# A change to a kernel

A Trainium2 kernel in Tile. Each change is traced through the code before it is run; then its result is given, and at the end why.

## The inputs

From the reference program:

~~~python
D_MODEL = 1024
BATCH = 1
SEQ = 512
DEPTH = 1
CHUNK = 64
HEAD_DIM = 64
N_BRANCH = 4
BRANCH_WIDTH = D_MODEL // N_BRANCH
CONV_WIDTH = 3
SC_WIDTH = BRANCH_WIDTH
SB_HEADS = BRANCH_WIDTH // HEAD_DIM
SB_WIDTH = SB_HEADS * HEAD_DIM
SB_BLOCK = 128
RW_HEADS = BRANCH_WIDTH // HEAD_DIM
RW_WIDTH = RW_HEADS * HEAD_DIM
RW_DECAY_LORA = 64
RW_A_LORA = 64
RW_GATE_LORA = 128
RW_GN_EPS = 64e-5
RW_DECAY_SCALE = math.exp(-0.5)
SG_GROUPS = 4
SG_WIDTH = BRANCH_WIDTH
SG_GROUP_WIDTH = SG_WIDTH // SG_GROUPS
SG_CHUNK = 128
D_FF = ((8 * D_MODEL // 3 + 127) // 128) * 128
RMS_EPS = 1e-6
LN_EPS = 1e-5
SC_OFF = 0
SB_OFF = SC_OFF + 3 * SC_WIDTH
RW_OFF = SB_OFF + 3 * SB_WIDTH
RW_COLS = 3 * RW_WIDTH + RW_DECAY_LORA + RW_A_LORA + RW_GATE_LORA
SG_OFF = RW_OFF + RW_COLS
GATE_OFF = SG_OFF + 2 * SG_WIDTH
IN_COLS = GATE_OFF + N_BRANCH * D_MODEL
kernel_name = "hybrid_gated_parallel_streaming_encoder"
~~~

The reference program's inputs, by name, type and shape:

~~~text
x: float32 [1, 512, 1024]
mix_norm_g: float32 [1, 1024]
w_in: float32 [1, 1024, 7168]
gate_b: float32 [1, 4096]
sc_conv_w: float32 [1, 3, 256]
sc_out: float32 [1, 256, 1024]
sb_out: float32 [1, 256, 1024]
rw_mu: float32 [1, 1024]
rw_w0: float32 [1, 256]
rw_w2: float32 [1, 64, 256]
rw_a0: float32 [1, 256]
rw_a2: float32 [1, 64, 256]
rw_g2: float32 [1, 128, 256]
rw_k_k: float32 [1, 256]
rw_k_a: float32 [1, 256]
rw_r_k: float32 [1, 4, 64]
rw_gn_g: float32 [1, 256]
rw_gn_b: float32 [1, 256]
rw_out: float32 [1, 256, 1024]
sg_ln_g: float32 [1, 256]
sg_ln_b: float32 [1, 256]
sg_w: float32 [1, 4, 128, 128]
sg_b: float32 [1, 4, 128]
sg_out: float32 [1, 256, 1024]
w_o: float32 [1, 1024, 1024]
ffn_norm_g: float32 [1, 1024]
w_up: float32 [1, 1024, 5632]
ffn_conv_w: float32 [1, 3, 5632]
w_down: float32 [1, 2816, 1024]
final_norm_g: float32 [1024]
~~~

## The kernel

This version passes the check below. Parts that the changes do not touch are left out, as marked.

~~~python
import math
from contextlib import ExitStack
import concourse.bass as bass
import concourse.tile as tile
from concourse import mybir
from concourse.masks import make_identity
from concourse._compat import with_exitstack
F32 = mybir.dt.float32
F32R = mybir.dt.float32r
AF = mybir.ActivationFunctionType
ALU = mybir.AluOpType
AX = mybir.AxisListType
P = 128
T = 512
D = 1024
NT = T // P
KT = D // P
DFF = 2816
FT = DFF // P
RMS_EPS = 1e-6
LN_EPS = 1e-5
GN_EPS = 64e-5
DECAY = math.exp(-0.5)
NEG = -1.0e30
NRA, NWA = 4, 7
NWB = 9
NACT = 8
YA, YB, YC, YD, YE, YF, YG, YH = 6, 16, 32, 20, 15, 5, 11, 3
Y1 = 3
YS = 2
WN = 19
WN2 = 5
ND = 3
FN = 4
NWARM = 12
WO = 10
LAST = ((0, 512), (512, 768), (768, 1024))
FC = 384
# ... lines 39 to 47 left out
):
    nc = tc.nc
    vec, act, pe, pool, sp = nc.vector, nc.scalar, nc.tensor, nc.gpsimd, nc.sync
    const = ctx.enter_context(tc.tile_pool(name="const", bufs=1))
    wA = ctx.enter_context(tc.tile_pool(name="wA", bufs=1))
    hpool = ctx.enter_context(tc.tile_pool(name="hpool", bufs=1))
    psum = ctx.enter_context(tc.tile_pool(name="psum", bufs=4, space=bass.MemoryType.PSUM))
    small = ctx.enter_context(tc.tile_pool(name="small", bufs=4))
    dram = ctx.enter_context(tc.tile_pool(name="dram", bufs=1, space=bass.MemoryType.DRAM))
    def open_pool(name, side="left"):
        st = ExitStack()
        p = st.enter_context(tc.tile_pool(name=name, bufs=1, side=side, reuse_waits="tile"))
        return p, st
    def bank(tag="mm"):
        return psum.tile([P, 512], F32, tag=tag, name=tag, bufs=4)
    npool, nst = open_pool("npool", "right")
    one = npool.tile([1, P], F32, name="one")
    vec.memset(one, 1.0)
    ones_f = npool.tile([P, P], F32, name="ones_f")
    vec.memset(ones_f, 1.0)
    g_row = npool.tile([KT, P], F32, name="g_row")
    eps = const.tile([P, 1], F32, name="eps")
# ... lines 70 to 72 left out
    def load_x(tt):
        xx = npool.tile([P, D], F32, tag="x0", name="x0", bufs=4)
        sp.dma_start(out=xx, in_=x[0, tt * P:(tt + 1) * P, :])
        x0.append(xx)
# ... lines 77 to 79 left out
    ident = const.tile([P, P], F32, name="ident")
    make_identity(nc, ident)
    def split(src, hi, lo, eng=vec):
        act.copy(hi, src)
        eng.tensor_tensor(out=lo, in0=src, in1=hi.bitcast(F32), op=ALU.subtract)
    wslots = [(wA, NRA, NWA)] * NWA
    n_piece = [0]
    def load_piece(k, parts):
        wp_, nr, nh = wslots[n_piece[0] % len(wslots)]
        n_piece[0] += 1
        raw = wp_.tile([P, 512], F32, tag="raw", name="raw", bufs=nr)
        hi = wp_.tile([P, 512], F32R, tag="whi", name="whi", bufs=nh)
        lo = wp_.tile([P, 512], F32R, tag="wlo", name="wlo", bufs=nh)
        rv = raw.rearrange("p (k c) -> p k c", k=k)
        for (sl, src) in parts:
            sp.dma_start(out=rv[:, :, sl], in_=src)
        return (raw, hi, lo), (hi.rearrange("p (k c) -> p k c", k=k), lo.rearrange("p (k c) -> p k c", k=k))
    def piece(k, parts):
        raw_hi_lo, hl = load_piece(k, parts)
        split(*raw_hi_lo)
        return hl
    def rows_of(w):
        return w.rearrange("(k p) c -> p k c", p=P)
    w_in_v = rows_of(w_in[0])
    w_up_v = rows_of(w_up[0])
    def col_unit(w, *cols, get=piece):
        n = 256 // len(cols)
        return [get(2, [(slice(n * i, n * i + n), w[:, 2 * h:2 * h + 2, c:c + n]) for i, c in enumerate(cols)]) for h in range(w.shape[1] // 2)]
    def row_unit(w, i):
        return [piece(1, [(slice(0, 512), w[:, i:i + 1, 512 * h:512 * h + 512])]) for h in range(2)]
    threads = {}
    def spawn(thread, gen):
        threads.setdefault(thread, []).append([gen, 0])
    def step(thread):
        while threads.get(thread):
            it = threads[thread][0]
            if it[1] > 0:
                it[1] -= 1
                return
            try:
                it[1] = (next(it[0]) or 1) - 1
                return
            except StopIteration:
                threads[thread].pop(0)
    def tick():
        for thread in list(threads):
            step(thread)
    def finish(thread, steps=None):
        while threads.get(thread) and steps != 0:
            threads[thread][0][1] = 0
            step(thread)
            steps = None if steps is None else steps - 1
    def mm3(ps, sh, sl, mh, ml, first, last):
        pe.matmul(ps, lhsT=sh, rhs=mh, start=first, stop=False)
        pe.matmul(ps, lhsT=sh, rhs=ml, start=False, stop=False)
        pe.matmul(ps, lhsT=sl, rhs=mh, start=False, stop=last)
        tick()
    hH = hpool.tile([P, KT, T], F32R, tag="hH", name="hH")
    hL = hpool.tile([P, KT, T], F32R, tag="hL", name="hL")
    def half_of(hf):
        return slice(512 * hf, 512 * hf + 512)
    def norm_sums(ss, xs, sq, hf):
        act.activation(out=sq[:, half_of(hf)], in_=xs[:, half_of(hf)], func=AF.Square, accum_out=ss[:, hf:hf + 1])
    def norm_factor(ss):
        s1 = small.tile([P, 1], F32, tag="s1", name="s1")
        vec.tensor_tensor(out=s1, in0=ss[:, 0:1], in1=ss[:, 1:2], op=ALU.add)
        rt = small.tile([P, 1], F32, tag="rt", name="rt")
        act.activation(out=rt, in_=s1, func=AF.Sqrt, scale=1.0 / D, bias=eps)
        rs = small.tile([P, 1], F32, tag="rs", name="rs")
        vec.reciprocal(out=rs, in_=rt)
        return rs
    def norm_start(np_, bufs=2):
        return (small.tile([P, 4], F32, tag="ss", name="ss"), np_.tile([P, D], F32, tag="sq", name="sq", bufs=1), np_.tile([P, D], F32, tag="xn", name="xn", bufs=bufs))
    def norm_to_h(np_, xs, gb, st, tt, early, wait=1, tag="mm"):
        ss, sq, xn = st
        rs = norm_factor(ss)
        if early:
            dg = np_.tile([P, P], F32, tag="diag", name="diag", bufs=2)
# ... lines 158 to 172 left out
    def gain(xn, xs, gb, hf):
        vec.tensor_tensor(out=xn[:, half_of(hf)], in0=xs[:, half_of(hf)], in1=gb[hf], op=ALU.mult)
# ... lines 175 to 179 left out
    gT_mix = npool.tile([P, KT, 1], F32, name="gT_mix")
    mix_rs, mix_pt = {}, {}
    def mix_stats(tt):
        ss, sq, _ = norm_start(npool)
        for hf in range(2):
            norm_sums(ss, x0[tt], sq, hf)
        mix_rs[tt] = norm_factor(ss)
    def mix_gain(tt, half):
        hf_ = npool.tile([P, 4, P], F32, tag="hf", name="hf", bufs=4)
        vec.tensor_tensor(out=hf_, in0=mix_pt[tt, half].rearrange("p (k t) -> p k t", k=4),
                          in1=gT_mix[:, half * 4:half * 4 + 4, :].broadcast_to([P, 4, P]), op=ALU.mult)
        return hf_, hH[:, half * 4:half * 4 + 4, tt * P:(tt + 1) * P], hL[:, half * 4:half * 4 + 4, tt * P:(tt + 1) * P]
# ... lines 192 to 200 left out
    stackA = npool.tile([P, P], F32, name="stackA")
    pool.memset(stackA, 0.0)
    r0 = 0
    def row_load(nm, src, n):
        nonlocal r0
        rows[nm] = r0
        sp.dma_start(out=stackA[r0:r0 + n, :], in_=src)
        r0 += n
# ... lines 209 to 222 left out
    stackB = npool.tile([P, P], F32, name="stackB")
    sp.dma_start(out=stackB, in_=fcw[0:P])
    with tc.manual_schedule(engines={mybir.EngineType.PE, mybir.EngineType.Activation, mybir.EngineType.DVE}):
        for tt in range(2):
            mix_stats(tt)
            dg = npool.tile([P, P], F32, tag="diag", name="diag", bufs=2)
# ... lines 229 to 242 left out
        split(*first[3][0], pool)
        vec.tensor_tensor(out=s0[2], in0=s0[0], in1=s0[1].bitcast(F32), op=ALU.subtract)
        split(*s1)
        s0, s1 = mix_gain(0, 1), mix_gain(1, 1)
        split(*s0)
        split(*s1)
        for tt in range(2, 4):
            mix_stats(tt)
            mix_xn[tt] = npool.tile([P, D], F32, tag="xn", name="xn", bufs=2)
            act.mul(mix_xn[tt], x0[tt], mix_rs[tt])
    def mix_rest():
        yield WN
        for tt in range(2, 4):
            for half in range(2):
                mix_pt[tt, half] = pt = bank("wk")
                for k in range(4):
                    ks = slice((half * 4 + k) * P, (half * 4 + k + 1) * P)
                    pe.transpose(out=pt[:, k * P:(k + 1) * P], in_=mix_xn[tt][:, ks], identity=ident)
                split(*mix_gain(tt, half))
            yield WN2
# ... lines 263 to 265 left out
    vecs = const.tile([P, 2 * P], F32, name="vecs")
    def col(nm, i):
        j = rows[nm] + i
        return vecs[:, j:j + 1]
    def ffc(k, i):
        r = k * 2 * FT + i
        return vecs[:, P + r:P + r + 1] if r < P else col("ffc", r - P)
    def turn_vectors():
        pv = bank("wk")
        pe.transpose(out=pv[:, 0:P], in_=stackA, identity=ident)
        pe.transpose(out=pv[:, P:2 * P], in_=stackB, identity=ident)
        vec.tensor_copy(vecs, pv[:, 0:2 * P])
        yield 2
    def gemm2(u):
        ps = [bank(), bank()]
        for ci, kt in [(ci, kt) for h in range(4) for ci in range(2) for kt in range(2 * h, 2 * h + 2)]:
            hi, lo = u[kt // 2]
            cs = slice(ci * P, (ci + 1) * P)
            mm3(ps[ci], hi[:, kt % 2, cs], lo[:, kt % 2, cs], hH[:, kt, :], hL[:, kt, :], kt == 0, kt == KT - 1)
        return ps
    def gemm2_halves(units, between):
        ps = [[bank(), bank()] for _ in units]
        for t2_ in range(2):
            t_ = slice(256 * t2_, 256 * t2_ + 256)
            for u, pu in zip(units, ps):
                for ci, kt in [(ci, kt) for h in range(4) for ci in range(2) for kt in range(2 * h, 2 * h + 2)]:
                    hi, lo = u[kt // 2]
                    cs = slice(ci * P, (ci + 1) * P)
                    mm3(pu[ci][:, t_], hi[:, kt % 2, cs], lo[:, kt % 2, cs], hH[:, kt, t_], hL[:, kt, t_], kt == 0, kt == KT - 1)
            if t2_ == 0:
                between()
        return ps
    ypool, yst = open_pool("ypool")
    yH, yL = {}, {}
    def y_split(br, j, src):
        tg, nb = {"a": ("yab", 2), "b": ("yab", 2), "c": ("yc", 2), "d": ("yd", 2)}[br]
        y = ypool.tile([P, 2, T], F32R, tag=tg, name="y", bufs=nb)
        yH[br, j], yL[br, j] = y[:, 0, :], y[:, 1, :]
        split(src, yH[br, j], yL[br, j])
    def mixed(ps, mi, nm, bufs=1):
        zs = rp.tile([P, T + 1], F32, tag="zs", name="zs", bufs=2)
        pool.memset(zs[:, 0:1], 0.0)
        act.copy(zs[:, 1:T + 1], ps)
        d = rp.tile([P, T], F32, tag="zd", name="zd")
        vec.tensor_tensor(out=d, in0=zs[:, 0:T], in1=zs[:, 1:T + 1], op=ALU.subtract)
        zm = rp.tile([P, T], F32, tag=nm, name=nm, bufs=bufs)
        vec.scalar_tensor_tensor(out=zm, in0=d, scalar=col("mu", mi), in1=zs[:, 1:T + 1], op0=ALU.mult, op1=ALU.add)
        return zm
    def c8(ap):
        return ap.rearrange("p (c t) -> p c t", t=64)
    def c42(ap):
        return ap.rearrange("p (q e t) -> p q e t", e=2, t=64)
    UB = [64, 0]
    AC = [0, 64]
    RC = [64, 0]
    scr = [dram.tile([8 * P, 16], F32, tag=f"scr{j}", name="scr") for j in range(2)]
    scr2 = [dram.tile([2, 8 * P, 16], F32, tag=f"scr2{j}", name="scr2") for j in range(2)]
    stage = [0]
    def rwkv_half(j, lora, xg, zk, zr, zv):
# ... lines 325 to 327 left out
        def t2(tag, nm=None, bufs=1):
            return (rt if tag in ("u0", "bo", "gT") else rp).tile([P, T], F32, tag=tag, name=nm or tag, bufs=bufs)
        def inst(tag, nm):
            return (rt if tag in ("u0", "abT") else rp).tile([P, 8, 64], F32, tag=tag, name=nm)
        def parts_of(src):
            qH = rp.tile([P, T], F32R, tag="tJ", name="qH")
            qL = rp.tile([P, T], F32R, tag="qL", name="qL")
            split(src, qH, qL)
            def head_sum(ps):
                for n, q_ in enumerate((qH, qL)):
                    pe.matmul(ps, lhsT=hones_r, rhs=q_, start=n == 0, stop=n == 1)
            return head_sum
# ... lines 340 to 350 left out
        vec.tensor_tensor_scan(out=cs, data0=scan_m.rearrange("p c t -> p (c t)"), data1=sg, initial=0.0, op0=ALU.mult, op1=ALU.add)
# ... lines 352 to 360 left out
        vec.tensor_scalar(out=ssm, in0=pss, scalar1=1e-24, scalar2=None, op0=ALU.max)
        wp = rp.tile([P, 8, 65], F32, tag="wp", name="wp", bufs=2)
# ... lines 363 to 369 left out
        k2 = t2("tK", "k2")
        vec.tensor_scalar(out=k2, in0=aa, scalar1=1.0, scalar2=col("k_a", j), op0=ALU.subtract, op1=ALU.mult)
        vec.scalar_tensor_tensor(out=k2, in0=k2, scalar=1.0, in1=zk, op0=ALU.add, op1=ALU.mult)
        rk = t2("tI", "rk")
        vec.scalar_tensor_tensor(out=rk, in0=zr, scalar=col("r_k", j), in1=k2, op0=ALU.mult, op1=ALU.mult)
# ... lines 375 to 379 left out
        vec.scalar_tensor_tensor(out=t1, in0=y0, scalar=-0.5, in1=ssm, op0=ALU.mult, op1=ALU.mult)
        vec.tensor_tensor(out=t1, in0=t1, in1=y0, op=ALU.mult)
        kkn = t2("tJ", "kkn")
        vec.scalar_tensor_tensor(out=kkn, in0=zk, scalar=col("k_k", j), in1=y0, op0=ALU.mult, op1=ALU.mult)
        vec.scalar_tensor_tensor(out=kkn, in0=t1, scalar=1.5, in1=kkn, op0=ALU.add, op1=ALU.mult)
        while j == 1 and stage[0] < 2:
            yield 1
        var = rp.tile([P, 4, 6, 64], F32, tag="var", name="var")
        act.copy(var[:, :, 0:6:5, :], c42(zv))
        w8 = wp.rearrange("p (q e) t -> p q e t", e=2)
        vec.tensor_tensor(out=var[:, :, 2:4, :], in0=c42(zr), in1=w8[:, :, :, 1:65], op=ALU.mult)
        vec.tensor_tensor(out=var[:, :, 1:5:3, :], in0=c42(kkn), in1=w8[:, :, :, 0:64], op=ALU.mult)
        kbt = rp.tile([P, 4, 4, 64], F32, tag="kbt", name="kbt")
        vec.tensor_tensor(out=kbt[:, :, 0:4:3, :], in0=c42(k2), in1=c42(wm), op=ALU.mult)
        vec.scalar_tensor_tensor(out=kkn, in0=kkn, scalar=-1.0, in1=aa, op0=ALU.mult, op1=ALU.mult)
        vec.tensor_tensor(out=kbt[:, :, 1:3, :], in0=c42(kkn), in1=c42(wm), op=ALU.mult)
        bo = t2("bo", bufs=2)
        vec.tensor_tensor(out=bo, in0=pb, in1=zv, op=ALU.mult)
        yield YB
        MT = rp.tile([P, 2, 2, 4, P], F32, tag="MT", name="MT")
        VAt = rp.tile([P, 8, 2, 64], F32, tag="VAt", name="VAt")
        KBx = rp.tile([P, 8, 2, 64], F32, tag="KBx", name="KBx")
        for hp in range(2):
# ... lines 403 to 412 left out
        dg = rp.tile([P, 8, 4, 16], F32, tag="tI", name="dg")
# ... lines 414 to 417 left out
        dc = rp.tile([P, 8, 16], F32, tag="dc", name="dc")
        vec.tensor_reduce(out=dc, in_=dg.rearrange("p i b c -> p i c b"), axis=AX.X, op=ALU.add)
# ... lines 420 to 433 left out
        ib = rp.tile([64, 4, 16, 16], F32, tag="kbt", name="ib")
# ... lines 435 to 444 left out
        Dc = rp.tile([P, 2, 8, 16], F32, tag="dc", name="Dc")
        for m in range(2):
            sp.dma_start(out=Dc[:, m], in_=scr2[j][m].rearrange("(i r) c -> r i c", i=8))
        Dm = rp.tile([P, 2, 8, 64], F32, tag="Dm", name="Dm")
# ... lines 449 to 452 left out
        def all_inst(fn):
            ps = bank("wk")
            for i in range(8):
                hp, q = divmod(i, 4)
                for e in range(2):
                    us = slice(UB[e], UB[e] + 64)
                    lt, rh = fn(i, hp, q, e, us)
                    pe.matmul(ps[us, i * 64:i * 64 + 64], lhsT=lt, rhs=rh, start=True, stop=True)
            return ps.rearrange("p (i c) -> p i c", i=8)
        def f_akv(i, hp, q, e, us):
            vs = slice(64 - us.start, P - us.start)
            return MT[vs, e, hp, q, AC[e]:AC[e] + 64], VAt[vs, 2 * q + e, hp, :]
# ... lines 465 to 471 left out
        vec.tensor_tensor(out=T32, in0=all_inst(lambda i, hp, q, e, us: (Dm[us, 1, i, :], P1[us, i, :])), in1=Dm[:, 0], op=ALU.add)
        TT = inst("tI", "TT")
        vec.tensor_tensor(out=TT, in0=all_inst(lambda i, hp, q, e, us: (P1[us, i, :], Dm[us, 1, i, :])), in1=Dm[:, 1], op=ALU.add)
        yield Y1
        P2 = rp.tile([P, 8, 32], F32, tag="P2", name="P2")
# ... lines 477 to 511 left out
        py = [bank("wk"), bank("wk")]
        def out_y(c, S):
            q, e = divmod(c, 2)
            for hp in range(2):
                ks = slice(64 * hp, 64 * hp + 64)
                oy = py[hp][64 * e:64 * e + 64, q * 64:q * 64 + 64]
                if c > 0:
                    pe.matmul(oy, lhsT=var[ks, q, 2 + e, :], rhs=S[ks, :], start=True, stop=False)
                pe.matmul(oy, lhsT=MT[:, e, hp, q, RC[e]:RC[e] + 64], rhs=VAt[:, c, hp, :], start=(c == 0), stop=True)
        for c in range(8):
# ... lines 522 to 526 left out
            else:
# ... lines 528 to 532 left out
                if c < 7:
                    Sw = rp.tile([P, 64], F32, tag="Sw", name="Sw", bufs=2)
                    vec.tensor_scalar(out=Sw, in0=S_prev, scalar1=wc, scalar2=None, op0=ALU.mult)
            yield YS
            if c < 7:
# ... lines 538 to 540 left out
                S_new = rp.tile([P, 64], F32, tag="S", name="S", bufs=3)
# ... lines 542 to 551 left out
        for hp in range(2):
            act.copy(Yt[:, hp:8:2, :], c8(py[hp])[:, 0:4, :])
        mean = small.tile([P, 8, 1], F32, tag="gmean", name="gmean")
        vec.tensor_reduce(out=mean, in_=Yt, axis=AX.X, op=ALU.add)
        vec.tensor_scalar(out=mean, in0=mean, scalar1=1.0 / 64, scalar2=None, op0=ALU.mult)
        vec.tensor_tensor(out=Yt, in0=Yt, in1=mean.broadcast_to([P, 8, 64]), op=ALU.subtract)
        ysq = inst("u0", "ysq")
        act.activation(out=ysq, in_=Yt, func=AF.Square)
        var_ = small.tile([P, 8, 1], F32, tag="gvar", name="gvar")
        vec.tensor_reduce(out=var_, in_=ysq, axis=AX.X, op=ALU.add)
        vec.tensor_scalar(out=var_, in0=var_, scalar1=1.0 / 64, scalar2=GN_EPS, op0=ALU.mult, op1=ALU.add)
        act.activation(out=var_, in_=var_, func=AF.Sqrt)
        rs = small.tile([P, 8, 1], F32, tag="grs", name="grs")
        vec.reciprocal(out=rs, in_=var_)
        vec.tensor_tensor(out=Yt, in0=Yt, in1=rs.broadcast_to([P, 8, 64]), op=ALU.mult)
        yield YD
        pt = bank("wk")
        for q in range(4):
            pe.transpose(out=pt[:, q * P:(q + 1) * P], in_=Yt[:, 2 * q:2 * q + 2, :].rearrange("p h n -> p (h n)"), identity=ident)
        yc = t2("u0", "yc")
        act.activation(out=yc, in_=pt, func=AF.Identity, scale=col("gn_g", j), bias=col("gn_b", j))
        vec.tensor_tensor(out=yc, in0=yc, in1=bo, op=ALU.add)
        vec.tensor_tensor(out=yc, in0=yc, in1=gT, op=ALU.mult)
        y_split("c", j, yc)
    pz, pz2 = gemm2_halves([u_first, u_second], lambda: (finish("norm"), spawn("norm", turn_vectors())))
    finish("norm")
    tri_f = npool.tile([P, P], F32, name="tri_f")
    pool.memset(tri_f, -1.0)
    pool.affine_select(out=tri_f, in_=tri_f, pattern=[[-1, P]], compare_op=ALU.is_ge, fill=0.0, base=0, channel_multiplier=1)
    neg_f = npool.tile([P, P], F32, name="neg_f")
    pool.memset(neg_f, NEG)
    pool.affine_select(out=neg_f, in_=neg_f, pattern=[[-1, P]], compare_op=ALU.is_ge, fill=0.0, base=0, channel_multiplier=1)
    tri_r = const.tile([P, P], F32R, name="tri_r")
    pool.tensor_copy(tri_r, tri_f)
    neg_r = const.tile([P, P], F32R, name="neg_r")
    pool.tensor_copy(neg_r, neg_f)
    mones_f = npool.tile([P, P], F32, name="mones_f")
    vec.memset(mones_f, -1.0)
    mones_r = const.tile([P, P], F32R, name="mones_r")
    vec.tensor_copy(mones_r, mones_f)
    ident_r = const.tile([P, P], F32R, name="ident_r")
    pool.tensor_copy(ident_r, ident)
    hones = npool.tile([P, P], F32, name="hones")
    vec.memset(hones, 0.0)
    vec.memset(hones[0:64, 0:64], 1.0)
    vec.memset(hones[64:P, 64:P], 1.0)
    hones_r = const.tile([P, P], F32R, name="hones_r")
    vec.tensor_copy(hones_r, hones)
    cmask = const.tile([P, 2, P], F32, name="cmask")
    pool.memset(cmask, 1.0)
    for hb in (0, 64):
        for par in (0, 1):
            ac, rc = (0, 64) if par == 0 else (64, 0)
            va = cmask[hb:hb + 64, par, ac:ac + 64]
            pool.affine_select(out=va, in_=va, pattern=[[1, 64]], compare_op=ALU.is_gt, fill=0.0, base=0, channel_multiplier=-1)
            vr = cmask[hb:hb + 64, par, rc:rc + 64]
            pool.affine_select(out=vr, in_=vr, pattern=[[1, 64]], compare_op=ALU.is_ge, fill=0.0, base=0, channel_multiplier=-1)
    omask = const.tile([P, 64], F32, name="omask")
    pool.memset(omask, 0.0)
    for b in range(4):
        v = omask[32 * b:32 * b + 32, 32 * (b % 2) + 16:32 * (b % 2) + 32]
        pool.memset(v, 1.0)
        pool.affine_select(out=v, in_=v, pattern=[[0, 16]], compare_op=ALU.is_gt, fill=0.0, base=16, channel_multiplier=-1)
    dmask = const.tile([P, 64], F32, name="dmask")
    pool.memset(dmask, 1.0)
    for b in range(2):
        v = dmask[64 * b:64 * b + 64, :].rearrange("p (b c) -> p b c", b=4)
        pool.affine_select(out=v, in_=v, pattern=[[-16, 4], [0, 16]], compare_op=ALU.is_ge, fill=0.0, base=0, channel_multiplier=1)
        pool.affine_select(out=v, in_=v, pattern=[[16, 4], [0, 16]], compare_op=ALU.is_ge, fill=0.0, base=15, channel_multiplier=-1)
    scan_m = const.tile([P, 8, 64], F32, name="scan_m")
    pool.memset(scan_m, 1.0)
    pool.memset(scan_m[:, :, 0:1], 0.0)
    nst.close()
    rt, rtst = open_pool("rt", "right")
    rp, rst = open_pool("rp", "right")
    w2a2 = rp.tile([P, 256], F32, name="w2a2")
    act.dma_start(out=w2a2[0:64, :], in_=rw_w2[0])
    act.dma_start(out=w2a2[64:P, :], in_=rw_a2[0])
    g2 = rp.tile([P, 256], F32, name="g2")
    act.dma_start(out=g2, in_=rw_g2[0])
    lora, xg = mixed(pz[0], 6, "lora"), mixed(pz[1], 7, "xg")
    act.activation(out=lora[0:64, :], in_=lora[0:64, :], func=AF.Tanh)
    act.activation(out=xg, in_=xg, func=AF.Sigmoid)
    zk0, zr0 = mixed(pz2[0], 2, "zk"), mixed(pz2[1], 0, "zr")
    pz = gemm2(col_unit(w_in_v, RW0 + 512))
    zv0, zv1 = mixed(pz[0], 4, "zv", 2), mixed(pz[1], 5, "zv", 2)
    spawn("rw", rwkv_half(0, lora, xg, zk0, zr0, zv0))
    tmp, tst = open_pool("tmp")
    pss2 = gemm2(col_unit(w_in_v, SC0))
    bg = []
    for j in range(2):
        ps = pss2[j]
        b_ = tmp.tile([P, T], F32, tag="scb", name="scb", bufs=2)
        act.copy(b_, ps)
        bg.append(b_)
    pss2 = gemm2(col_unit(w_in_v, SC0 + 256))
    cg = []
    for j in range(2):
        ps = pss2[j]
        c_ = tmp.tile([P, T], F32, tag="scc", name="scc", bufs=2)
        act.copy(c_, ps)
        cg.append(c_)
    pss2 = gemm2(col_unit(w_in_v, SC0 + 512))
    for j in range(2):
        ps = pss2[j]
        cx = tmp.tile([P, T], F32, tag="scx", name="scx", bufs=2)
        vec.tensor_tensor(out=cx, in0=ps, in1=cg[j], op=ALU.mult)
        ca = cg[j]
        act.activation(out=ca, in_=cx, func=AF.Copy, scale=col("sc", 4 + j))
        vec.scalar_tensor_tensor(out=ca[:, 1:T], in0=cx[:, 0:T - 1], scalar=col("sc", 2 + j), in1=ca[:, 1:T], op0=ALU.mult, op1=ALU.add)
        vec.scalar_tensor_tensor(out=ca[:, 2:T], in0=cx[:, 0:T - 2], scalar=col("sc", j), in1=ca[:, 2:T], op0=ALU.mult, op1=ALU.add)
        vec.tensor_tensor(out=ca, in0=ca, in1=bg[j], op=ALU.mult)
        y_split("a", j, ca)
    tst.close()
    gp, gst = open_pool("gp")
    lngb = gp.tile([P, 2, 256], F32, name="lngb")
    sp.dma_start(out=lngb[:, 0, :], in_=sg_ln_g.broadcast_to([P, 256]))
    sp.dma_start(out=lngb[:, 1, :], in_=sg_ln_b.broadcast_to([P, 256]))
    ws = gp.tile([P, 4, P], F32, name="ws")
    pool.dma_start(out=ws, in_=sg_w[0].rearrange("g t s -> t g s"))
    pool.affine_select(out=ws, in_=ws, pattern=[[0, 4], [-1, P]], compare_op=ALU.is_ge, fill=0.0, base=0, channel_multiplier=1)
    wsT = gp.tile([P, 4, P], F32, name="wsT")
    psg = [bank() for _ in range(NT)]
    for kt in range(KT):
        hi, lo = piece(1, [(slice(0, 512), w_in_v[:, kt:kt + 1, SG0:SG0 + 512])])
        for tt in range(NT):
            t_ = slice(tt * P, (tt + 1) * P)
            mm3(psg[tt], hH[:, kt, t_], hL[:, kt, t_], hi[:, 0, :], lo[:, 0, :], kt == 0, kt == KT - 1)
    uv = gp.tile([P, NT, 512], F32, name="uv")
    mv = gp.tile([P, NT, 2], F32, name="mv")
    for tt in range(NT):
        ps = psg[tt]
        act.activation(out=uv[:, tt, :], in_=ps, func=AF.Gelu_apprx_tanh)
        st = small.tile([P, 6], F32, tag="bst", name="bst")
        vec.bn_stats(out=st, in_=uv[:, tt, 256:512])
        vec.bn_aggr(out=mv[:, tt, :], in_=st)
    def sg_tail():
        pt = bank("wk")
        for g in range(4):
            pe.transpose(out=pt[:, g * P:(g + 1) * P], in_=ws[:, g, :], identity=ident)
        vec.tensor_copy(wsT, pt.rearrange("p (g t) -> p g t", g=4))
        rstd = gp.tile([P, NT, 1], F32, name="lrstd")
        vec.tensor_scalar(out=rstd, in0=mv[:, :, 1:2], scalar1=LN_EPS, scalar2=None, op0=ALU.add)
        act.activation(out=rstd, in_=rstd, func=AF.Sqrt)
        rst2 = gp.tile([P, NT, 1], F32, name="lrst2")
        vec.reciprocal(out=rst2, in_=rstd)
        for tt in range(NT):
            vn = uv[:, tt, 256:512]
            vec.tensor_scalar(out=vn, in0=vn, scalar1=mv[:, tt, 0:1], scalar2=rst2[:, tt, :], op0=ALU.subtract, op1=ALU.mult)
            vec.tensor_tensor(out=vn, in0=vn, in1=lngb[:, 0, :], op=ALU.mult)
            vec.tensor_tensor(out=vn, in0=vn, in1=lngb[:, 1, :], op=ALU.add)
        yield YG
        for g in range(4):
            pm = bank("wk")
            gs = slice(64 * g, 64 * g + 64)
            pe.matmul(pm[:, 0:256], lhsT=wsT[:, g, :], rhs=uv[:, :, 256 + 64 * g:320 + 64 * g], start=True, stop=True)
            vec.scalar_tensor_tensor(out=uv[:, :, gs], in0=pm[:, 0:256].rearrange("p (n c) -> p n c", n=4), scalar=col("sg_b", g),
                                     in1=uv[:, :, gs], op0=ALU.add, op1=ALU.mult)
        yield YH
        for j in range(2):
            pt = bank("wk")
            for tt in range(NT):
                pe.transpose(out=pt[:, tt * P:(tt + 1) * P], in_=uv[:, tt, j * P:(j + 1) * P], identity=ident)
            y_split("d", j, pt)
    spawn("sg", sg_tail())
    step("sg")
    pz = gemm2(col_unit(w_in_v, RW0 + 256 + P, RW0 + P))
    zk1, zr1 = mixed(pz[0], 3, "zk"), mixed(pz[1], 1, "zr")
    spawn("rw1", rwkv_half(1, lora, xg, zk1, zr1, zv1))
    finish("sg")
    gst.close()
    mpool, mst = open_pool("mpool")
    mg = mpool.tile([P, KT, T], F32, name="mg")
    outs = {"a": sc_out, "b": sb_out, "c": rw_out, "d": sg_out}
    def gates(br, first, last, dds=range(4)):
        bi = "abcd".index(br)
        for dd in dds:
            ug = col_unit(w_in_v, GATE0 + bi * D + dd * 256)
            (uo,) = col_unit(rows_of(outs[br][0]), dd * 256)
            pgate = gemm2(ug)
            for ci in range(2):
                d = 2 * dd + ci
                gt = mpool.tile([P, T], F32, tag="gate", name="gate", bufs=2)
                act.activation(out=gt, in_=pgate[ci], func=AF.Sigmoid, bias=col("gate_b", bi * 8 + d))
                pb = bank()
                for k in range(2):
                    cs = slice(ci * P, (ci + 1) * P)
                    mm3(pb, uo[0][:, k, cs], uo[1][:, k, cs], yH[br, k], yL[br, k], k == 0, k == 1)
                if first:
                    vec.tensor_tensor(out=mg[:, d, :], in0=pb, in1=gt, op=ALU.mult)
                else:
                    vec.tensor_tensor(out=gt, in0=pb, in1=gt, op=ALU.mult)
                    vec.tensor_tensor(out=mg[:, d, :], in0=mg[:, d, :], in1=gt, op=ALU.add)
                if last:
                    split(mg[:, d, :], mgH[:, d, :], mgL[:, d, :])
    gates("a", True, False)
    gates("d", False, False, range(ND))
    finish("rw")
    while stage[0] < 4:
        finish("rw1", 1)
    rst.close()
    apool, ast = open_pool("apool", "right")
    HS = [slice(0, 64), slice(64, P)]
    qS, qL, kS, vS = [], [], [], []
    def lo_of(out, src, hi):
        vec.tensor_tensor(out=out, in0=src, in1=hi.bitcast(F32), op=ALU.subtract)
    pss2 = gemm2(col_unit(w_in_v, SB0))
    for j in range(2):
        ps = pss2[j]
        qs = apool.tile([P, 2, T], F32R, tag="qS", name="qS", bufs=2)
        ql = apool.tile([P, T], F32R, tag="qL", name="qL", bufs=2)
        for hp in range(2):
            own, oth = HS[hp], HS[1 - hp]
            act.mul(qs[own, hp, :], ps[own, :], 0.125)
            act.mul(qs[oth, hp, :], ps[own, :], 0.125)
            vec.scalar_tensor_tensor(out=ql[own, :], in0=ps[own, :], scalar=0.125, in1=qs[own, hp, :].bitcast(F32), op0=ALU.mult, op1=ALU.subtract)
        qS.append(qs)
        qL.append(ql)
    pss2 = gemm2(col_unit(w_in_v, SB0 + 256))
    for j in range(2):
        ps = pss2[j]
        ks = apool.tile([P, 2, T], F32R, tag="kS", name="kS", bufs=2)
        for hp in range(2):
            own, oth = HS[hp], HS[1 - hp]
            act.copy(ks[own, hp, :], ps[own, :])
            lo_of(ks[oth, hp, :], ps[own, :], ks[own, hp, :])
        kS.append(ks)
    pss2 = gemm2(col_unit(w_in_v, SB0 + 512))
    for j in range(2):
        ps = pss2[j]
        v = apool.tile([P, T], F32, tag="vT", name="vT", bufs=2)
        act.copy(v, ps)
        pt = bank("wk")
        for s in range(4):
            pe.transpose(out=pt[:, s * P:(s + 1) * P], in_=v[:, s * P:(s + 1) * P], identity=ident)
        vs = apool.tile([P, 2, NT, P], F32R, tag="vS", name="vS", bufs=2)
        for hp in range(2):
            own, oth = HS[hp], HS[1 - hp]
            src = pt.rearrange("p (s c) -> p s c", s=4)[:, :, own]
            act.copy(vs[:, hp, :, own], src)
            lo_of(vs[:, hp, :, oth], src, vs[:, hp, :, own])
        vS.append(vs)
    OFF = [0, 512, 1024, 896]
    W = [512, 384, 256, 128]
    def attention():
        for j in range(2):
            yt = apool.tile([P, T], F32, tag="yt", name="yt", bufs=2)
            for hp in range(2):
                own, oth = HS[hp], HS[1 - hp]
                zb = [bank("wk"), bank("wk"), bank("wk")]
                def zreg(si, t0=0):
                    b, o = divmod(OFF[si], 512)
                    return zb[b][:, o + t0:o + W[si]]
                for si in range(4):
                    pe.matmul(zreg(si), lhsT=kS[j][:, hp, si * P:(si + 1) * P], rhs=qS[j][:, hp, si * P:T], start=(si != 3), stop=False)
                    pe.matmul(zreg(si), lhsT=kS[j][own, hp, si * P:(si + 1) * P], rhs=qL[j][own, si * P:T], start=False, stop=False)
                    pe.matmul(zreg(si)[:, 0:P], lhsT=ident_r, rhs=neg_r, start=False, stop=(si != 1))
                yield Y1
                az = apool.tile([P, 1280], F32, tag="az", name="az", bufs=2)
                spH = apool.tile([P, 1280], F32R, tag="spH", name="spH", bufs=2)
                spL = apool.tile([P, 1280], F32R, tag="spL", name="spL", bufs=2)
                BR = [(0, 512, 512), (512, 1024, 512), (1024, 1280, 256)]
                for b, (a, e, w) in enumerate(BR):
                    act.activation(out=az[:, a:e], in_=zb[b][:, 0:w], func=AF.Abs)
                act.activation(out=az, in_=az, func=AF.Exp, scale=-1.0)
                act.activation(out=az, in_=az, func=AF.Ln, bias=1.0)
                for b, (a, e, w) in enumerate(BR):
                    vec.scalar_tensor_tensor(out=az[:, a:e], in0=zb[b][:, 0:w], scalar=0.0, in1=az[:, a:e], op0=ALU.max, op1=ALU.add)
                split(az, spH, spL)
                yield YE
                for si in range(4):
                    for sj in range(si, 4):
                        lt = tri_r if sj == si else mones_r
                        reg = zreg(si, (sj - si) * P)
                        for n, s_ in enumerate((spH, spL)):
                            pe.matmul(reg, lhsT=lt, rhs=s_[:, OFF[sj]:OFF[sj] + W[sj]], start=False, stop=(sj == 3 and n == 1), skip_group_check=True)
                aH = apool.tile([P, 1280], F32R, tag="spH", name="aH", bufs=2)
                aL = apool.tile([P, 1280], F32R, tag="spL", name="aL", bufs=2)
                for b, (a, e, w) in enumerate(BR):
                    act.activation(out=az[:, a:e], in_=zb[b][:, 0:w], func=AF.Exp)
                for a, e in ((0, 512), (512, 1280)):
                    split(az[:, a:e], aH[:, a:e], aL[:, a:e])
                yield YF
                po = bank("wk")
                for si in range(4):
                    cols = slice(OFF[si], OFF[si] + W[si])
                    for n, a_ in enumerate((aH, aL)):
                        pe.matmul(po[:, si * P:T], lhsT=vS[j][:, hp, si, :], rhs=a_[:, cols], start=(si == 0 and n == 0), stop=(si == 3 and n == 1))
                act.copy(yt[own, :], po[oth, :])
                vec.tensor_tensor(out=yt[own, :], in0=po[own, :], in1=yt[own, :], op=ALU.add)
            y_split("b", j, yt)
    spawn("rw", attention())
    gates("d", False, False, range(ND, 4))
    finish("rw1")
    gates("c", False, False)
    finish("rw")
    ast.close()
    rtst.close()
    fpool, fst = open_pool("fpool", "right")
    xt = fpool.tile([P, NT, D], F32, name="xt")
    mhl, mhst = open_pool("mhl", "right")
    mgH = mhl.tile([P, KT, T], F32R, name="mgH")
    mgL = mhl.tile([P, KT, T], F32R, name="mgL")
    gates("b", False, True)
    def tok_gemm(sh, sl, nk, units, first_nk, finish, last=None):
        banks = {}
        def go(tt, kt, hfs, cols=slice(0, 512)):
            if tt not in banks:
                banks[tt] = [bank("mm" if tt % 2 == 0 else "wk") for _ in range(2)]
            t_ = slice(tt * P, (tt + 1) * P)
            for hf in hfs:
                hi, lo = units[kt][hf]
                mm3(banks[tt][hf][:, cols], sh(kt)[:, t_], sl(kt)[:, t_], hi[:, 0, cols], lo[:, 0, cols], kt == 0, kt == nk - 1)
        for kt in range(first_nk):
            for tt in range(NT):
                go(tt, kt, (0, 1))
        for tt in range(NT):
            if last and tt == NT - 1:
                for n, (a, e) in enumerate(LAST):
                    hf, cols = a // 512, slice(a % 512, (e - 1) % 512 + 1)
                    if n == 0:
                        banks[tt] = [bank("wk"), bank("wk")]
                    elif n > 1:
                        banks[tt][hf] = bank("mm")
                    for kt in range(nk):
                        go(tt, kt, (hf,), cols)
                    last(tt, n, a, e, banks[tt][hf][:, cols])
                break
            for hfs in ((0, 1),) if tt < NT - 1 else ((0,), (1,)):
                for kt in range(first_nk, nk):
                    go(tt, kt, hfs)
                for hf in hfs:
                    finish(tt, hf, banks[tt][hf])
    mst.close()
    yst.close()
    wB, wst = open_pool("wB")
    wslots[:] = [(wA, NRA, NWA)] * NWA + [(wB, 2, NWB)] * NWB
    n_piece[0] = 0
    gb_ffn = fpool.tile([P, D], F32, tag="gb", name="gb_ffn")
    act.dma_start(out=gb_ffn, in_=ffn_norm_g.broadcast_to([P, D]))
    for tt in range(NT):
        sp.dma_start(out=xt[:, tt, :], in_=x[0, tt * P:(tt + 1) * P, :])
    def add_x(tt, hf, bk):
        vec.tensor_tensor(out=xt[:, tt, half_of(hf)], in0=xt[:, tt, half_of(hf)], in1=bk, op=ALU.add)
    uo = [row_unit(rows_of(w_o[0]), i) for i in range(KT)]
    sts = {}
    def fin_o(tt, hf, bk):
        add_x(tt, hf, bk)
        if hf == 0:
            sts[tt] = norm_start(fpool)
        norm_sums(sts[tt][0], xt[:, tt, :], sts[tt][1], hf)
        gb = [gb_ffn[:, half_of(i)] for i in range(2)]
        if tt == NT - 1:
            gain(sts[tt][2], xt[:, tt, :], gb, hf)
        if hf == 1:
            spawn("norm", norm_to_h(fpool, xt[:, tt, :], gb, sts[tt], tt, tt == NT - 1, WO))
            step("norm")
    hH = hpool.tile([P, KT, T], F32R, tag="hH", name="h2H")
    hL = hpool.tile([P, KT, T], F32R, tag="hL", name="h2L")
    tok_gemm(lambda kt: mgH[:, kt, :], lambda kt: mgL[:, kt, :], KT, uo, FN, fin_o)
    mhst.close()
    gb_fin = fpool.tile([P, D], F32, tag="gb", name="gb_fin")
    act.dma_start(out=gb_fin, in_=final_norm_g.rearrange("(o c) -> o c", o=1).broadcast_to([P, D]))
    fp, fpst = open_pool("fp")
    aH, aL = {}, {}
    def conv(ps, i, tag):
        t0 = fp.tile([P, T], F32, tag=tag, name=tag, bufs=2)
        act.activation(out=t0, in_=ps, func=AF.Copy, scale=ffc(2, i))
        vec.scalar_tensor_tensor(out=t0[:, 1:T], in0=ps[:, 0:T - 1], scalar=ffc(1, i), in1=t0[:, 1:T], op0=ALU.mult, op1=ALU.add)
        vec.scalar_tensor_tensor(out=t0[:, 2:T], in0=ps[:, 0:T - 2], scalar=ffc(0, i), in1=t0[:, 2:T], op0=ALU.mult, op1=ALU.add)
        return t0
    def up_pair(i):
        u = col_unit(w_up_v, i * P, DFF + i * P)
        pu = gemm2_halves([u], lambda: finish("norm"))[0] if i == 0 else gemm2(u)
        ga = conv(pu[0], i, "ga")
        act.activation(out=ga, in_=ga, func=AF.Silu)
        va = conv(pu[1], FT + i, "va")
        vec.tensor_tensor(out=va, in0=va, in1=ga, op=ALU.mult)
        aH[i] = fp.tile([P, T], F32R, tag="aH", name="aH", bufs=NACT)
        aL[i] = fp.tile([P, T], F32R, tag="aL", name="aL", bufs=NACT)
        split(va, aH[i], aL[i])
    def fin_last(tt, n, a, e, bk):
        parts = LAST if tt == NT - 1 else ((0, 512), (512, D))
        cols = slice(a, e)
        vec.tensor_tensor(out=xt[:, tt, cols], in0=xt[:, tt, cols], in1=bk, op=ALU.add)
        if n == 0:
            sts[tt] = norm_start(fpool) + (small.tile([P, 1], F32, tag="part", name="part"),)
        ss, sq, xn, part = sts[tt]
        act.activation(out=sq[:, cols], in_=xt[:, tt, cols], func=AF.Square, accum_out=ss[:, n:n + 1])
        vec.tensor_tensor(out=xn[:, cols], in0=xt[:, tt, cols], in1=gb_fin[:, cols], op=ALU.mult)
        if n == 0:
            vec.tensor_scalar(out=part, in0=ss[:, 0:1], scalar1=1.0 / D, scalar2=RMS_EPS, op0=ALU.mult, op1=ALU.add)
        elif n < len(parts) - 1:
            vec.scalar_tensor_tensor(out=part, in0=ss[:, n:n + 1], scalar=1.0 / D, in1=part, op0=ALU.mult, op1=ALU.add)
        else:
            rt_ = small.tile([P, 1], F32, tag="rt", name="rt")
            act.activation(out=rt_, in_=ss[:, n:n + 1], func=AF.Sqrt, scale=1.0 / D, bias=part)
            rs = small.tile([P, 1], F32, tag="rs", name="rs")
            vec.reciprocal(out=rs, in_=rt_)
            vec.tensor_scalar(out=xn[:, 0:FC], in0=xn[:, 0:FC], scalar1=rs, scalar2=None, op0=ALU.mult)
            sp.dma_start(out=out[0, tt * P:(tt + 1) * P, 0:FC], in_=xn[:, 0:FC])
            act.mul(xn[:, FC:D], xn[:, FC:D], rs)
            sp.dma_start(out=out[0, tt * P:(tt + 1) * P, FC:D], in_=xn[:, FC:D])
    def fin_half(tt, hf, bk):
        fin_last(tt, hf, 512 * hf, 512 * hf + 512, bk)
    GROUPS = [(0, 6), (6, 12), (12, 18), (18, 22)]
    for a, e in GROUPS:
        for i in range(a, e):
            up_pair(i)
        ud = [row_unit(rows_of(w_down[0]), i) for i in range(a, e)]
        tok_gemm(lambda kt: aH[a + kt], lambda kt: aL[a + kt], e - a, ud, 0, *((fin_half, fin_last) if e == FT else (add_x,)))
    fpst.close()
    wst.close()
    fst.close()
_INS = ["x", "mix_norm_g", "w_in", "gate_b", "sc_conv_w", "sc_out", "sb_out", "rw_mu", "rw_w0", "rw_w2",
        "rw_a0", "rw_a2", "rw_g2", "rw_k_k", "rw_k_a", "rw_r_k", "rw_gn_g", "rw_gn_b", "rw_out", "sg_ln_g",
        "sg_ln_b", "sg_w", "sg_b", "sg_out", "w_o", "ffn_norm_g", "w_up", "ffn_conv_w", "w_down", "final_norm_g"]
_OUTS = [((1, 512, 1024), "float32")]
def kernel(**inputs):
    import numpy as _np
    import concourse.bacc as _bacc
    import concourse.tile as _tile
    from concourse import mybir as _mybir
    from concourse.bass_utils import run_bass_kernel_spmd as _run
    nc = _bacc.Bacc("TRN2", target_bir_lowering=False, num_devices=1)
    arrays, args = {}, []
    for name in _INS:
        a = _np.ascontiguousarray(inputs[name])
        arrays[f"in_{name}_dram"] = a
        args.append(nc.dram_tensor(f"in_{name}_dram", a.shape, _mybir.dt.from_np(a.dtype), kind="ExternalInput").ap())
    for i, (shape, dtype) in enumerate(_OUTS):
        dt = _mybir.dt.from_np(_np.dtype(dtype))
        args.append(nc.dram_tensor(f"out_{i}_dram", shape, dt, kind="ExternalOutput").ap())
    with _tile.TileContext(nc) as tc:
        hybrid_encoder_layer(tc, *args)
    r = _run(nc, [arrays], core_ids=[0])
    got = tuple(r.results[0][f"out_{i}_dram"] for i in range(len(_OUTS)))
    return got[0]
~~~

## The check

Each version is built for the chip and then run in the instruction-level simulator with its race detector on. The run must end, and the outputs must be finite and agree with the reference within bounds. A version can fail by a data race, a semaphore race, a deadlock, NaN or inf, wrong values, a read of memory that it has not written, or a refusal by the build. The simulator fills memory that was never written with NaN and refuses most reads of bytes that still belong to an earlier tile. Tile gives a tile its slot at its first write; tiles of one tag take their slots in the order in which the code first writes them, while other ready work may be reordered; a deadlock over slots is found when the kernel is built. The race detector takes semaphore waits and drains, with what follows from them, as order. Queue order serves between TensorE's matmuls and transposes, except in the row-tile case below; on another engine it does not order a compute instruction's write after an earlier compute instruction's read, whatever the distance. It also counts as data races, when nothing orders them, two engines on one PSUM bank and 32-partition quadrant, reads included; two matmuls from different row tiles of one tiling mode into one bank and quadrant; and two Pool instructions in which different Q7 cores both read or both write the same 16 partitions, the cores being counted from each operand's start partition. A wait on an engine's compute instruction covers its earlier compute instructions. Most reads of SBUF or PSUM bytes last written under another tensor's name are refused, padding included.

## Change 1, to the kernel above

~~~diff
--- before.py
+++ after.py
@@ -759,12 +759,12 @@
     for j in range(2):
         ps = pss2[j]
         qs = apool.tile([P, 2, T], F32R, tag="qS", name="qS", bufs=2)
-        ql = apool.tile([P, T], F32R, tag="qL", name="qL", bufs=2)
+        ql = apool.tile([P, 2, T], F32R, tag="qL", name="qL", bufs=2)
         for hp in range(2):
-            own, oth = HS[hp], HS[1 - hp]
-            act.mul(qs[own, hp, :], ps[own, :], 0.125)
-            act.mul(qs[oth, hp, :], ps[own, :], 0.125)
-            vec.scalar_tensor_tensor(out=ql[own, :], in0=ps[own, :], scalar=0.125, in1=qs[own, hp, :].bitcast(F32), op0=ALU.mult, op1=ALU.subtract)
+            own = HS[hp]
+            for to in HS:
+                act.mul(qs[to, hp, :], ps[own, :], 0.125)
+                vec.scalar_tensor_tensor(out=ql[to, hp, :], in0=ps[own, :], scalar=0.125, in1=qs[own, hp, :].bitcast(F32), op0=ALU.mult, op1=ALU.subtract)
         qS.append(qs)
         qL.append(ql)
     pss2 = gemm2(col_unit(w_in_v, SB0 + 256))
@@ -804,7 +804,7 @@
                     return zb[b][:, o + t0:o + W[si]]
                 for si in range(4):
                     pe.matmul(zreg(si), lhsT=kS[j][:, hp, si * P:(si + 1) * P], rhs=qS[j][:, hp, si * P:T], start=(si != 3), stop=False)
-                    pe.matmul(zreg(si), lhsT=kS[j][own, hp, si * P:(si + 1) * P], rhs=qL[j][own, si * P:T], start=False, stop=False)
+                    pe.matmul(zreg(si), lhsT=kS[j][:, hp, si * P:(si + 1) * P], rhs=qL[j][:, hp, si * P:T], start=False, stop=False)
                     pe.matmul(zreg(si)[:, 0:P], lhsT=ident_r, rhs=neg_r, start=False, stop=(si != 1))
                 yield Y1
                 az = apool.tile([P, 1280], F32, tag="az", name="az", bufs=2)
~~~

### Trace

1. The diff, hunk by hunk.
 - Hunk 1, allocation: `ql` becomes `[P, 2, T]` F32R, tag "qL", bufs=2, in `apool`. A slot goes from 2048 to 4096 bytes per partition, 4 KiB more for the tag.
 - Hunk 1, loop: `oth` goes. For each `hp`, `for to in HS` writes `qs[to, hp, :]` on ScalarE and then `ql[to, hp, :]` on VectorE, reading `ps[own, :]` and `qs[own, hp, :]`.
 - Hunk 2: the second score matmul takes `kS[j][:, hp, ...]` and `qL[j][:, hp, ...]`, so K goes from 64 to 128. Output banks and flags are unchanged.

2. Space. Printed `apool` tags, in KiB: qS 8, qL 8 (was 4), kS 8, vT 4, vS 8, yt 4, az 10, spH 10, spL 10, which is 70. `apool` opens after `rst.close()`, in the place of `rp`, with `rt` still open beneath. `rp` coexisted with `mpool`, and its printed tags come to about 65 KiB before the tiles in left-out lines (among them `aa`, `wm`, `P1`). The exact total cannot be formed, since part of `rwkv_half` is left out. Nothing printed shows an overflow.

3. Hunk 2 arithmetic. `kS[own, hp]` holds the rounded K and `kS[oth, hp]` its remainder, from `act.copy(ks[own, hp, :], ps[own, :])` and `lo_of(ks[oth, hp, :], ...)`. If `ql` holds the q remainder in both halves, the 128-row product is k_hi·q_lo + k_lo·q_lo. The old one was k_hi·q_lo alone, so the extra term belongs to the exact product. Shapes for si=0: lhsT [128, 128], rhs [128, 512], output 512 columns in one bank. For si=3: rhs [128, 128], output 128 columns at offset 384 of `zb[1]`. Both are legal, and both operands start at partition 0. The old 64-row tile positions disappear, so no row-tile question is added. The intended mathematics is right.

4. VectorE operands. For hp=0, to=HS[1], the inputs start at partition 0 and the output at 64; for hp=1, to=HS[0], the inputs start at 64 and the output at 0. `ps` is in PSUM and `qs` in SBUF, so there is one tensor input from PSUM and one from SBUF. The Trainium skill's hazard of two SBUF inputs in different quadrants therefore does not arise, and its limit of one PSUM tensor input per VectorE instruction is kept.

5. Loop by hand, j=0, hp=0, own=HS[0]=0:64.
 - to=HS[0]: ScalarE writes `qs[0:64, 0, :]`; VectorE reads `qs[0:64, 0, :]`, just written, and writes `ql[0:64, 0, :]`.
 - to=HS[1]: ScalarE writes `qs[64:128, 0, :]`; VectorE again reads `qs[0:64, 0, :]` and writes `ql[64:128, 0, :]`.
 Every read has its producer earlier in the code. hp=0 is sound.

6. j=0, hp=1, own=HS[1]=64:128. Does `for to in HS` still write the own half first?
 - to=HS[0]=0:64: ScalarE writes `qs[0:64, 1, :]`. VectorE then reads `in1=qs[own, hp, :]`, which is `qs[64:128, 1, :]`. The writes to this `qs` so far are `[0:64, 0]`, `[64:128, 0]` and `[0:64, 1]`. None covers it.
 - to=HS[1]: only now does `act.mul(qs[to, hp, :], ...)` write `qs[64:128, 1, :]`.
 The old code wrote `qs[own, hp, :]` first for both values of `hp`; the new loop takes HS in fixed order, so for hp=1 the other half comes first.

7. Could scheduling rescue the read? Dependencies follow the traced order, so the later ScalarE write of `qs[64:128, 1, :]` is a write after this read and must wait for it. No schedule puts it ahead. The fault is certain.

8. What lies in those bytes? The slot is given at `act.mul(qs[0:64, 0, :], ...)`, and `apool` takes the space that `rp` gave back at `rst.close()`, where tiles such as `w2a2`, `g2` and `zs` had been written under other names. Reading them under `qs` is refused. If some byte was never written, it is a read of unwritten memory, holding NaN. Either way the bad read is the VectorE instruction itself, before any score matmul uses `ql`.

9. Remaining places. j=1 takes the second qS slot and repeats the fault at hp=1. `ql[64:128, 1, :]` is computed after its producer and is right. `qL[j][:, hp]` in `attention()` is otherwise fully written: four blocks for each j. The added VectorE and ScalarE reads of `ps` touch one bank from two engines, and Tile serialises same-bank pairs, so no race is found there.

10. Weighing. Hunk 2 and the operand rules close, and space shows no overflow in print. The certain fault, met first at j=0, hp=1, to=HS[0], is the read of `qs[64:128, 1, :]` before its only write. The forecast is a refused read of bytes this tile has not written, ahead of any NaN or wrong score downstream.

Verdict before the run: it reads memory that it has not written, or goes out of bounds (chance of passing: 3 in 100).

### Result

The version read memory that it had not written, or went out of bounds.

~~~text
RuntimeError: Attempt to read data for sbuf tensor qS_2985 (id: 463) accessed memory that's potentially conflicting with
  - zs_1583 (line 306, id: 254)
  - zd_1586 (line 309, id: 255)
~~~

## Trying a fix

Step 6 found this fault: at `hp=1`, `to=HS[0]`, VectorE reads `qs[64:128, 1, :]` before its only write. The message names `qS_2985` over bytes of `zs_1583` and `zd_1586`, earlier tiles of `rp`, as step 8 expected. A repair must write the own half before either `ql` block reads it.

~~~diff
--- before.py
+++ after.py
@@ -762,6 +762,6 @@
         ql = apool.tile([P, 2, T], F32R, tag="qL", name="qL", bufs=2)
         for hp in range(2):
-            own = HS[hp]
-            for to in HS:
+            own, oth = HS[hp], HS[1 - hp]
+            for to in (own, oth):
                 act.mul(qs[to, hp, :], ps[own, :], 0.125)
                 vec.scalar_tensor_tensor(out=ql[to, hp, :], in0=ps[own, :], scalar=0.125, in1=qs[own, hp, :].bitcast(F32), op0=ALU.mult, op1=ALU.subtract)
~~~

With `(own, oth)` the first pass writes `qs[own, hp, :]` on ScalarE before VectorE reads it, for both values of `hp`, and all four `ql` blocks are still written before the 128-row matmul. The product only gains k_lo·q_lo. The remaining risk is space: `qL` grows by 4 KiB per partition, printed `apool` tags total 70 KiB, and the build already reached simulation with that size. A pass is likely. Chance of passing: 93 in 100.

The patched version passed the check.

The pass confirms that writing the own half first removes the refused read, and that the 4 KiB added to `qL` fits; the patched version was not run on a chip. The patch cures the fault and keeps both halves of `ql` and the 128-row matmul. It gives up nothing of the change and adds no ordering beyond the data's own. No other printed place shows the slip.

## Why change 1 failed

The deciding rule is the check's: most reads of bytes last written under another tensor's name are refused, and this one is. Before the change, `qs[own, hp, :]` was the first write of each `hp`, which protected the VectorE read that follows.

By the code a chip would be harmed: the lower half of `ql` at hp=1 becomes 0.125·q minus leftover bytes of `rp` and enters the 128-row score matmul. The size of the error is not run.

The trace in hindsight. The forecast was right. Step 6 decided it, and step 7 closed the escape by scheduling.

One clause is false: step 9 speaks of added ScalarE reads of `ps`, but `act.mul` reads it twice for each `hp` before and after the change; only the VectorE reads grow, from one to two. Its finding of no race does not depend on that count, and the patched version passed with the same reads.

The message shows that leftover bytes, as in step 8, are among those read. Of the examples there, `zs` is confirmed; `w2a2` and `g2` are not named. Step 2 left the full space total open because of left-out lines; the build reached the simulator, so this version fitted.

To carry over. When a loop that writes one half and derives another value from it is rewritten to run over both halves in fixed order, run it for each outer index and check that the half being read is written first.
